# A change to a kernel

A Trainium2 kernel in Tile for eight cores. Each change is traced through the code before it is run; then its result is given, and at the end why.

## The inputs

From the reference program:

~~~python
D_MODEL = 2048
BATCH = 1
SEQ = 512
DEPTH = 1
N_META = 16
CHUNK = 64
BLOCK = 128
PAD = BLOCK - N_META
CONV_W = 4
EPS = 1e-6
NEG = -1e30
DN_HEADS = 6
DN_DK = 128
DN_DV = 128
GLA_HEADS = 5
GLA_DK = 64
GLA_DV = 128
GLA_RANK = 16
GLA_NORMALIZER = 16.0
FOX_HEADS = 5
FOX_D = 128
DN_W = DN_HEADS * DN_DV
DN_KW = DN_HEADS * DN_DK
GLA_KW = GLA_HEADS * GLA_DK
GLA_W = GLA_HEADS * GLA_DV
FOX_W = FOX_HEADS * FOX_D
MIX_W = DN_W + GLA_W + FOX_W
DN_CONV_CH = 2 * DN_KW + DN_W
COL_SIZES = (DN_KW, DN_KW, DN_W, DN_W, DN_HEADS, DN_HEADS,
             GLA_KW, GLA_KW, GLA_W, GLA_W, GLA_RANK,
             FOX_W, FOX_W, FOX_W, FOX_W, FOX_HEADS)
IN_COLS = sum(COL_SIZES)
kernel_name = 'hymba_style_deltanet_gla_fox_hybrid'
_drawn_inputs = setup_float32
def setup_float32(seed: int = 0) -> dict:
    key = jax.random.key(0)
    ks = jax.random.split(key, 16)
    f32 = jnp.float32
    x = jax.random.normal(ks[0], (BATCH, SEQ, D_MODEL), f32)
    meta_tokens = jax.random.normal(ks[1], (N_META, D_MODEL), f32)
    norm_w = 1.0 + 0.02 * jax.random.normal(ks[2], (DEPTH, D_MODEL), f32)
    w_in = jax.random.normal(ks[3], (DEPTH, D_MODEL, IN_COLS), f32) * D_MODEL ** -0.5
    conv_w = jax.random.normal(ks[4], (DEPTH, CONV_W, DN_CONV_CH), f32) * CONV_W ** -0.5
    a_log = jnp.log(jax.random.uniform(ks[5], (DEPTH, DN_HEADS), f32, 1.0, 16.0))
    dt = jnp.exp(jax.random.uniform(ks[6], (DEPTH, DN_HEADS), f32, math.log(1e-3), math.log(1e-1)))
    dt_bias = dt + jnp.log(-jnp.expm1(-dt))
    dn_norm_w = 1.0 + 0.02 * jax.random.normal(ks[7], (DEPTH, DN_DV), f32)
    w_gk2 = jax.random.normal(ks[8], (DEPTH, GLA_RANK, GLA_KW), f32) * GLA_RANK ** -0.5
    b_gk = 0.1 * jax.random.normal(ks[9], (DEPTH, GLA_KW), f32)
    gla_norm_w = 1.0 + 0.02 * jax.random.normal(ks[10], (DEPTH, GLA_DV), f32)
    b_f = 2.0 + 0.5 * jax.random.normal(ks[11], (DEPTH, FOX_HEADS), f32)
    w_out = jax.random.normal(ks[12], (DEPTH, MIX_W, D_MODEL), f32) * (MIX_W ** -0.5) * (2 * DEPTH) ** -0.5
    final_norm_w = 1.0 + 0.02 * jax.random.normal(ks[13], (D_MODEL,), f32)
    return {'x': x, 'meta_tokens': meta_tokens, 'norm_w': norm_w, 'w_in': w_in, 'conv_w': conv_w,
            'a_log': a_log, 'dt_bias': dt_bias, 'dn_norm_w': dn_norm_w, 'w_gk2': w_gk2,
            'b_gk': b_gk, 'gla_norm_w': gla_norm_w, 'b_f': b_f, 'w_out': w_out,
            'final_norm_w': final_norm_w}
def setup_float32(seed=0):
    import zlib
    import numpy as np
    out = dict(_drawn_inputs(seed))
    spreads = {}
    factors = {'norm_w': 4.449,
     'a_log': 4.117,
     'dn_norm_w': 8.0,
     'b_gk': 5.891,
     'gla_norm_w': 8.0,
     'b_f': 4.113,
     'final_norm_w': 2.774}
    for name, (base, spread) in spreads.items():
        noise = np.random.default_rng([zlib.crc32(name.encode()), seed]).standard_normal(out[name].shape)
        drawn = base * np.exp(spread * noise) if base else spread * noise
        out[name] = jnp.asarray(drawn.astype(out[name].dtype))
    for name, factor in factors.items():
        out[name] = (out[name] * factor).astype(out[name].dtype)
    return out
def setup_inputs():
    return {k: jnp.asarray(v).astype(jnp.bfloat16) for k, v in setup_float32(0).items()}
~~~

## The kernel

This version passes the check below. Parts that the changes do not touch are left out, as marked.

~~~python
import concourse.bass as bass
from concourse import mybir
from concourse.replica_groups import get_cc_xor_peer_info
BF = mybir.dt.bfloat16
F32 = mybir.dt.float32
A = mybir.AluOpType
AF = mybir.ActivationFunctionType
GROUPS = [list(range(8))]
NM = 16
T = 528
KT = 16
EPS = 1e-6
C_DQ, C_DK, C_DV, C_DZ, C_DB, C_DA = 0, 768, 1536, 2304, 3072, 3078
C_GQ, C_GK, C_GV, C_GZ, C_GL = 3084, 3404, 3724, 4364, 5004
C_FQ, C_FK, C_FV, C_FZ, C_FF = 5020, 5660, 6300, 6940, 7580
def input_shard_spec():
    return {"w_out": (None, None, ("core_a", "core_b", "hbm"))}
def bc(ap, shape):
    while len(ap.shape) < len(shape):
        ap = ap.unsqueeze(len(ap.shape))
    return ap.to_broadcast(shape)
def dsl(s, n):
    return slice(s, s + n) if isinstance(s, int) else bass.ds(s, n)
def mid_bc(ap, n):
    p, f = ap.shape
    return ap.unsqueeze(1).to_broadcast([p, n, f])
class K:
    def __init__(self, tc, ins, outs):
        self.tc, self.nc, self.ins, self.outs = tc, tc.nc, ins, outs
    def pt(self, tag, shape, dt=F32):
        return self.ps.tile(shape, dt, name=tag, bufs={"p": 2, "g": 2, "d": 3}[tag])
    def m0_init(self, pool):
        nc = self.nc
        self.m0t = self.ps.tile([128, 512], F32, name="m0")
# ... lines 35 to 37 left out
        for _ in range(4):
# ... lines 39 to 46 left out
    def constants(self, pool):
        nc = self.nc
        c = self.c = {}
        def sel(name, dtype, op, pattern_step=-1, base=0, ch=1):
            t = pool.tile([128, 128], dtype, name=name)
            nc.gpsimd.affine_select(
                t[:], c["one_f" if dtype == F32 else "one_b"][:], pattern=[[pattern_step, 128]],
                compare_op=op, fill=0.0, base=base, channel_multiplier=ch)
            c[name] = t
            return t
        for nm, dt in (("one_b", BF), ("one_f", F32)):
            c[nm] = pool.tile([128, 128], dt, name=nm)
            nc.gpsimd.memset(c[nm][:], 1.0)
            sel("id_b" if dt == BF else "id_f", dt, A.is_equal)
# ... lines 61 to 64 left out
        nc.gpsimd.affine_select(sg[:], c["one_f"][:, 0:NM], pattern=[[-8, NM]], compare_op=A.is_ge, fill=0.0, base=0, channel_multiplier=1)
        nc.gpsimd.affine_select(sg[:], sg[:], pattern=[[8, NM]], compare_op=A.is_ge, fill=0.0, base=7, channel_multiplier=-1)
        sel("triu_f", F32, A.is_ge, 1, 0, -1)
        sel("sl_f", F32, A.is_gt)
        sel("sl_b", BF, A.is_gt)
        sel("il_b", BF, A.is_ge)
        sel("iu_b", BF, A.is_ge, 1, 0, -1)
        bd = pool.tile([128, 128], BF, name="bd")
        nc.gpsimd.memset(bd[:], 0.0)
        for b in range(4):
            nc.gpsimd.memset(bd[32 * b:32 * b + 32, 32 * b:32 * b + 32], 1.0)
        c["sld_b"] = pool.tile([128, 128], BF, name="sld_b")
# ... lines 77 to 98 stand in the diff
        self.xnat = xf[:, :, 0:2048]
        self.fin = [xf[:, t, :].rearrange("p (r c) -> p r c", r=8) for t in range(4)]
        raw = self.raw = top.tile([74, 128], BF, name="praw")
        rawn = self.rawn = top.tile([16, 128], BF, name="prawn")
        self.mt = top.tile([NM, 2048], BF, name="mt")
        self.mtf = top.tile([128, 256], BF, name="mtf")
        g = self.gp = top.tile([128, 17], BF, name="gp")
        self.w2all = top.tile([17, 320], BF, name="w2all")
        for c in range(4):
            self.x_dma(c)
        nc.scalar.dma_start(out=rawn[:], in_=ins["norm_w"][0].rearrange("(k p) -> k p", p=128))
# ... lines 110 to 114 left out
    def pool_loads(self):
        nc, ins, g = self.nc, self.ins, self.gp
        for o, n, nm in ((0, 6, "dt_bias"), (6, 6, "a_log"), (12, 5, "b_f")):
            nc.gpsimd.dma_start(out=g[:, o:o + n], in_=ins[nm][0].partition_broadcast(128))
        nc.gpsimd.dma_start(out=self.w2all[0:16, :], in_=ins["w_gk2"][0])
        nc.gpsimd.dma_start(out=self.w2all[16:17, :], in_=ins["b_gk"][:, :])
    def norm_cols(self, pool):
        nc = self.nc
        ps = self.pt("d", [128, 16], BF)
        nc.tensor.transpose(ps[:], self.rawn[:], self.c["id_b"][0:16, 0:16])
        self.nwc = pool.tile([128, 16], F32, name="nwc")
        nc.vector.tensor_copy(self.nwc[:], ps[:])
    def conv_cols(self, pool):
        nc = self.nc
        ps = self.pt("d", [128, 74], BF)
        nc.tensor.transpose(ps[:], self.raw[:], self.c["id_b"][0:74, 0:74])
        self.pc = pool.tile([128, 74], F32, name="pcols")
        nc.vector.tensor_copy(self.pc[:], ps[:])
# ... lines 133 to 139 left out
    def begin(self, pool):
        self.spool = pool
        self.hT = pool.tile([128, KT, T], BF, name="hT")
        self.rb = pool.tile([128, T], F32, name="rb")
# ... lines 144 to 150 left out
    def meta_h(self):
        nc, c = self.nc, self.c
        pmt = self.pt("d", [128, KT, NM], BF)
        for k in range(KT):
            nc.tensor.transpose(pmt[:, k, :], self.mt[:, 128 * k:128 * k + 128], c["id_b"][0:NM, 0:NM])
        nc.vector.tensor_tensor(self.hT[:, :, 0:NM], pmt[:], bc(self.nwc[:, 0:KT], [128, KT, NM]), A.mult)
# ... lines 157 to 161 left out
    def x_block(self, k):
        nc = self.nc
        ps = self.pt("d", [128, 4, 128], BF)
        for t in range(4):
            nc.tensor.transpose(ps[:, t, :], self.xnat[:, t, 128 * k:128 * k + 128], self.c["id_b"][:])
        psv = ps[:].rearrange("p a b -> p (a b)")
        nc.vector.tensor_scalar(self.hT[:, k, NM:T], psv, self.nwc[:, k:k + 1], None, A.mult)
    def x_sumsq(self, h):
        nc = self.nc
        sl = slice(1024 * h, 1024 * h + 1024)
        for t in range(4 - h):
            nc.scalar.activation(self.sqj[1][:], self.xnat[:, t, sl], AF.Square, accum_out=self.ssq[:, t, h:h + 1])
    def rstd(self, wsm, nsm):
        nc, c = self.nc, self.c
        rb = self.rb
        ss = self.sst
        pmm = self.pt("d", [NM, 1])[:]
        nc.tensor.matmul(pmm, c["seg16"][:], self.mss[:], start=True, stop=True)
        nc.scalar.activation(ss[:, 0:4], ss[:, 0:4], AF.Ln, scale=1.0 / 2048, bias=c["eps"][:])
        nc.scalar.activation(ss[0:NM, 4:5], pmm, AF.Ln, scale=1.0 / 2048, bias=c["eps"][0:NM])
        nc.scalar.activation(self.rcol[:, 0:4], ss[:, 0:4], AF.Exp, scale=-0.5)
        nc.scalar.activation(self.rcol[0:NM, 4:5], ss[0:NM, 4:5], AF.Exp, scale=-0.5)
        pr = self.pt("d", [128, 512])
        for t in range(4):
            nc.tensor.matmul(pr[:, 128 * t:128 * t + 128], bc(self.rcol[:, t:t + 1], [128, 128]), c["id_f"][:], start=True, stop=True)
        pm = self.pt("d", [128, NM])[:]
        nc.tensor.matmul(pm, bc(self.rcol[0:NM, 4:5], [NM, 128]), c["id_f"][0:NM, 0:NM], start=True, stop=True)
        nc.scalar.copy(rb[:, NM:T], pr[:])
        nc.scalar.copy(rb[:, 0:NM], pm)
        return self.proj_small_mm(wsm, nsm)
    def wtile(self, pool, name, cols):
        t = pool.tile([128, KT, sum(n for _, n in cols)], BF, name=name)
        return t, cols
    def wpart(self, wt, eng, k0=0, k1=KT):
# ... lines 196 to 198 left out
        for s, n in cols:
            src = w[:, k0:k1, s:s + n] if isinstance(s, int) else w[:, k0:k1, bass.ds(s, n)]
            eng.dma_start(out=t[:, k0:k1, o:o + n], in_=src)
# ... lines 202 to 206 left out
    def hidden(self, pool, wk, wsm, nsm, h=None, hB=None):
        wd = None
        with self.tc.manual_schedule(engines={mybir.EngineType.PE, mybir.EngineType.DVE, mybir.EngineType.Activation}):
            self.begin(pool)
            for k in range(KT):
                self.x_block(k)
                if k % 8 == 7:
                    self.x_sumsq(k // 8)
                if k == 7 and h is not None:
                    self.conv_cols(pool)
                if k == 11:
                    self.meta_h()
            self.meta_sumsq()
            self.sst = pool.tile([128, 5], F32, name="sstot")
            self.nc.vector.tensor_tensor(self.sst[:, 0:4], self.ssq[:, :, 0], self.ssq[:, :, 1], A.add)
            if h is not None:
# ... lines 223 to 230 stand in the diff
    def proj_small_mm(self, wsm, nsm):
        m = self.m0(5 * nsm).rearrange("p (t c) -> p t c", t=5)
        for t in range(5):
            lo = NM + 128 * t if t < 4 else 0
            for k in range(KT):
                self.mm0(m[:, t, :], self.hT[:, k, lo:lo + 128], wsm[:, k, :])
        return m
    def proj_small(self, m, nsm):
        nc = self.nc
        sm = self.spool.tile([128, 5, nsm], F32, name="sm")
        nc.gpsimd.memset(sm[:, 4, :], 0.0)
        nc.vector.tensor_tensor(sm[:, 0:4, :], m[:, 0:4, :], bc(self.rcol[:, 0:4], [128, 4, nsm]), A.mult)
        nc.vector.tensor_scalar(sm[0:NM, 4, :], m[0:NM, 4, :], self.rcol[0:NM, 4:5], None, A.mult)
        return sm
    def proj_T(self, w, meta=True):
        nc = self.nc
        ps = self.pt("p", [128, 512])
        pm = self.m0(NM) if meta else None
        for k in range(KT):
            nc.tensor.matmul(ps[:], w[:, k, :], self.hT[:, k, NM:T], start=k == 0, stop=k == KT - 1)
            if meta:
                self.mm0(pm, w[:, k, :], self.hT[:, k, 0:NM])
        return ps, pm
    def proj_tok(self, w, off, dst):
        nc = self.nc
        ps = self.pt("p", [128, 4, 128])
        pm = self.pt("g", [NM, 128])
        for t in range(5):
            lo, r = (NM + 128 * t, 128) if t < 4 else (0, NM)
            o = ps[:, t, :] if t < 4 else pm[:]
            for k in range(KT):
                nc.tensor.matmul(o, self.hT[:, k, lo:lo + r], w[:, k, off:off + 128],
                                 start=k == 0 and t in (0, 4), stop=k == KT - 1, skip_group_check=True)
        nc.vector.tensor_tensor(dst[:, 0:4, :], ps[:], bc(self.rcol[:, 0:4], [128, 4, 128]), A.mult)
        nc.scalar.activation(dst[0:NM, 4, :], pm[:], AF.Copy, scale=self.rcol[0:NM, 4:5])
    def evict_T(self, dst_m, dst_x, pr):
        nc = self.nc
        ps, pm = pr
        nc.vector.tensor_tensor(dst_x, ps[:], self.rb[:, NM:T], A.mult)
        if dst_m is not None:
            nc.vector.tensor_tensor(dst_m, pm, self.rb[:, 0:NM], A.mult)
    def sigmoid(self, pool, z, n):
        nc = self.nc
        e = pool.tile([128, n], F32, name="silu_e", bufs=2)
        nc.scalar.activation(e[:], z, AF.Exp, scale=-1.0)
        nc.scalar.activation(e[:], e[:], AF.Ln, bias=1.0)
        sg = pool.tile([128, n], BF, name="silu_s", bufs=2)
        nc.scalar.activation(sg[:], e[:], AF.Exp, scale=-1.0)
        return sg
    def zgate(self, pool, w, name):
        nc = self.nc
        pr = self.proj_T(w, meta=False)
        z = pool.tile([128, 512], BF, name="zraw", bufs=2)
        self.evict_T(None, z[:], pr)
# ... lines 285 to 289 left out
    def softplus(self, pool, out, u, shape, tag):
        nc = self.nc
        t = pool.tile(shape, F32, name=tag)
        nc.vector.scalar_tensor_tensor(t[:], u, -1.0, u, A.mult, A.min)
        nc.scalar.activation(t[:], t[:], AF.Exp)
        nc.scalar.activation(t[:], t[:], AF.Ln, bias=1.0)
        nc.vector.scalar_tensor_tensor(out, u, 0.0, t[:], A.max, A.add)
    def out_norm(self, pool, po, wcol, tag, name):
        nc, c = self.nc, self.c
        o2 = pool.tile([128, 512], BF, name="o2")
        nc.scalar.activation(o2[:], po, AF.Square)
        ss = self.pt(tag, [128, 512])
        nc.tensor.matmul(ss[:], c["one_b"][:], o2[:], start=True, stop=True)
        rs = pool.tile([128, 512], F32, name="ors")
        nc.scalar.activation(rs[:], ss[:], AF.Ln, scale=1.0 / 128, bias=c["eps"][:])
        rsb = pool.tile([128, 512], BF, name="orsb")
        nc.scalar.activation(rsb[:], rs[:], AF.Exp, scale=-0.5)
        tt = pool.tile([128, 512], BF, name="on" + name)
        nc.vector.scalar_tensor_tensor(tt[:], po, wcol, rsb[:], A.mult, A.mult)
        return tt
    def dn_pre(self, pool, pr):
        nc = self.nc
        pre = pool.tile([128, 3 + T], BF, name="dnpre", bufs=2)
        nc.vector.memset(pre[:, 0:3], 0.0)
        self.evict_T(pre[:, 3:3 + NM], pre[:, 3 + NM:3 + T], pr)
        return pre
    def dn_conv(self, pool, pre, wd, name, meta=True):
        nc = self.nc
        pc = self.pt("p", [128, 512])
# ... lines 319 to 321 left out
        lo = 0 if meta else NM
        if meta:
            pm = self.m0(NM)
# ... lines 325 to 329 left out
        dst = pool.tile([128, T], BF, name=name)
# ... lines 331 to 363 left out
        E = pool.tile([128, 4, 128], BF, name="dgE")
# ... lines 365 to 373 left out
        nc.vector.tensor_tensor(Em[:], Em[:], c["sl_b"][0:NM, 0:NM], A.mult)
        self.dg = dict(beta=beta, eg=eg, Ei=Ei, Ed=Ed, Eo=Eo, Em=Em)
    def dn_inverse(self, pool, kT):
# ... lines 377 to 379 left out
        PT = lambda dt=F32, n=128: self.pt("d", [128, 4, n], dt)
        k2 = pool.tile([128, T], BF, name="dk2")
# ... lines 382 to 386 left out
        rk = pool.tile([128, 5], F32, name="drk")
# ... lines 388 to 396 left out
        pk = PT()
# ... lines 398 to 409 left out
        def transp(src, name, eng=0, dst=None):
# ... lines 411 to 431 left out
        P, Q = Ud, Ld
        for s in range(4):
            last = s == 3
            pq = mm4(P, Q)
            if not last:
                pp = mm4(Q, P)
            Q = ev(pq, f"dQ{s}", 1)
            if not last:
                P = ev(pp, f"dP{s}", 0)
# ... lines 441 to 460 left out
        P, Q = Um, Lm
        for s in range(3):
            last = s == 2
            pq = mmm(P[:], Q[:])
# ... lines 465 to 467 left out
            if not last:
                P = evm(pp, f"dPm{s}")
            Q = Q2
# ... lines 471 to 475 left out
    def dn_out(self, pool, qT, kT, vT, inv):
# ... lines 477 to 479 left out
        N6, Nm, rk, c1, c2, cw = inv
        PT = lambda dt=F32, n=128: self.pt("d", [128, 4, n], dt)
        def ch(t):
            return slice(NM + 128 * t, NM + 128 * t + 128)
        def transp(src, name, eng=0):
            p = PT(BF)
            for t in range(4):
                nc.tensor.transpose(p[:, t, :], src[:, t, :], idb[:])
            d = pool.tile([128, 4, 128], BF, name=name)
            (nc.vector.tensor_copy if eng == 0 else nc.scalar.copy)(d[:], p[:])
# ... lines 490 to 495 left out
        rq = pool.tile([128, 4], F32, name="drq")
        nc.scalar.activation(rq[:], pn, AF.Ln, bias=c["eps"][:])
        nc.scalar.activation(rq[:], rq[:], AF.Exp, scale=-0.5)
        nc.vector.tensor_scalar(rq[:], rq[:], 128.0 ** -0.5, None, A.mult)
        rqe = pool.tile([128, 4], F32, name="drqe")
        nc.vector.scalar_tensor_tensor(cw[:], c2[:], -1.0, g["eg"][:, 0, :], A.mult, A.mult)
        nc.vector.tensor_tensor(rqe[:], rq[:], g["eg"][:, 0, 0:4], A.mult)
        dq = pool.tile([128, 4, 128], BF, name="ddq")
        for t in range(4):
            nc.gpsimd.tensor_scalar(dq[:, t, :], idb[:], rqe[:, t:t + 1], None, A.mult)
        B4 = lambda col: bc(col, [128, 4, 128])
# ... lines 507 to 513 left out
        Kd = pool.tile([128, 4, 128], BF, name="dKd")
# ... lines 515 to 517 left out
        nc.vector.tensor_tensor(Kd[:], pkt[:], B4(g["eg"][:, 1, 0:4]), A.mult)
# ... lines 519 to 521 left out
        nc.scalar.copy(Qt[:], pqt[:])
        pmt = self.pt("d", [NM, 2, 128], BF)
# ... lines 524 to 526 left out
        Km = pool.tile([NM, 128], BF, name="dKm")
        nc.vector.tensor_scalar(Vm[:], pmt[:, 0, :], c1[0:NM, 4:5], None, A.mult)
        nc.vector.tensor_scalar(Km[:], pmt[:, 1, :], g["eg"][0:NM, 1, 4:5], None, A.mult)
# ... lines 530 to 533 left out
        for t in range(4):
            nc.vector.scalar_tensor_tensor(QK[:, t, :], pqk[:, t, :], rq[:, t:t + 1], g["Ei"][:, t, :], A.mult, A.mult)
        QKT = transp(QK, "dQKT", 1)
        UW = pool.tile([128, 4, 256], BF, name="dUW")
        for hlf in range(2):
            p = self.pt("d", [128, 2, 256], F32)
# ... lines 540 to 542 left out
            (nc.vector.tensor_copy if hlf else nc.scalar.copy)(UW[:, 2 * hlf:2 * hlf + 2, :], p[:])
        pum = self.pt("d", [NM, 128], F32)
        nc.tensor.matmul(pum[:], Nm[:], Vm[:], start=True, stop=True)
        Umv = pool.tile([NM, 128], BF, name="dUmv")
        nc.scalar.copy(Umv[:], pum[:])
        pf = PT()
        for t in range(3):
            nc.tensor.matmul(pf[:, t, :], UW[:, t, 128:256], Kd[:, t, :], start=True, stop=True)
        FT = pool.tile([128, 3, 128], BF, name="dFT")
        nc.scalar.copy(FT[:], pf[:, 0:3, :])
        Sb = pool.tile([128, 4, 128], BF, name="dSb")
        Sf = pool.tile([128, 4, 128], F32, name="dSf")
        ps0 = self.pt("d", [128, 128], F32)
        nc.tensor.matmul(ps0[:], Km[:], Umv[:], start=True, stop=True)
        nc.vector.tensor_copy(Sb[:, 0, :], ps0[:])
        nc.vector.tensor_copy(Sf[:, 0, :], ps0[:])
        for t in range(3):
            p = self.pt("d", [128, 128], F32)
            nc.tensor.matmul(p[:], Kd[:, t, :], UW[:, t, 0:128], start=True, stop=False)
            nc.tensor.matmul(p[:], FT[:, t, :], Sb[:, t, :], start=False, stop=True)
            gl = g["eg"][:, 2, t:t + 1]
            nc.vector.scalar_tensor_tensor(Sb[:, t + 1, :], Sf[:, t, :], gl, p[:], A.mult, A.add)
            if t < 2:
                nc.vector.scalar_tensor_tensor(Sf[:, t + 1, :], Sf[:, t, :], gl, p[:], A.mult, A.add)
        pq_ = PT()
        for t in range(4):
            nc.tensor.matmul(pq_[:, t, :], Qt[:, t, :], dq[:, t, :], start=True, stop=False)
            nc.tensor.matmul(pq_[:, t, :], UW[:, t, 128:256], QKT[:, t, :], start=False, stop=True)
        QE = pool.tile([128, 4, 128], BF, name="dQE")
        nc.scalar.copy(QE[:], pq_[:])
        po = PT()
        for t in range(4):
# ... lines 575 to 678 stand in the diff
        nc.gpsimd.memset(glT[:], 1.0)
        smb = pool.tile([128, 5, 16], BF, name="smb")
        nc.vector.tensor_copy(smb[:], gl)
        pgl = self.pt("g", [16, 4, 128], BF)
        for t in range(4):
            nc.tensor.transpose(pgl[:, t, :], smb[:, t, :], self.c["id_b"][:])
        pgm = self.pt("g", [16, NM], BF)
        nc.tensor.transpose(pgm[:], smb[0:NM, 4, :], self.c["id_b"][0:NM, 0:NM])
        nc.vector.tensor_copy(glT[0:16, NM:T], pgl[:].rearrange("p a b -> p (a b)"))
        nc.vector.tensor_copy(glT[0:16, 0:NM], pgm[:])
        return glT
    def fox(self, pool, qT, kT, vt, ffc, name):
# ... lines 691 to 694 left out
        self.softplus(pool, lf[:], u[:], [128, 5], "fut")
        m16 = pool.tile([128, 1], F32, name="fm16")
        nc.gpsimd.affine_select(m16[:], c["one_f"][:, 0:1], pattern=[[0, 1]], compare_op=A.is_ge,
                                fill=0.0, base=NM - 1, channel_multiplier=-1)
        nc.vector.tensor_tensor(lf[:, 4:5], lf[:, 4:5], m16[:], A.mult)
        pt = self.m0(5)
        self.mm0(pt, c["one_f"][:], lf[:])
        tot = pool.tile([128, 5], F32, name="ftot")
        nc.vector.tensor_copy(tot[:], pt)
        off = pool.tile([128, 4], F32, name="foff")
        nc.vector.tensor_copy(off[:, 0:1], tot[:, 4:5])
        for t in range(3):
            nc.vector.tensor_tensor(off[:, t + 1:t + 2], off[:, t:t + 1], tot[:, t:t + 1], A.add)
# ... lines 708 to 710 left out
        Cb = pool.tile([128, T], F32, name="fCb")
        pcb = self.pt("d", [128, 4, 128], F32)
        for t in range(4):
            nc.tensor.matmul(pcb[:, t, :], c["one_f"][:], tl[:, t, :], start=True, stop=True)
        for t in range(4):
            nc.vector.tensor_scalar(Cb[:, NM + 128 * t:NM + 128 * t + 128], pcb[:, t, :], off[:, t:t + 1], None, A.add)
        pcm = self.m0(NM)
        self.mm0(pcm, c["one_f"][:], tl[:, 4, 0:NM])
        nc.vector.tensor_copy(Cb[:, 0:NM], pcm)
        pl = [self.pt("d", [128, 512]) for _ in range(3)]
        place = ((0, 0), (1, 0), (0, 128), (2, 0))
        p1, p2 = [], []
        for t in range(4):
# ... lines 724 to 728 left out
            nc.tensor.matmul(p[:, nx - 128:nx], c["id_b"][:], c["neg"][:], start=False, stop=True, skip_group_check=True)
# ... lines 730 to 734 left out
        for t in range(4):
            nx = 128 * (t + 1)
            L = pool.tile([128, NM + nx], F32, name=f"fL{t}")
            nc.vector.tensor_tensor(L[:, 0:NM], p2[t], Cb[:, 0:NM], A.add)
            nc.vector.tensor_tensor(L[:, NM:NM + nx], p1[t], Cb[:, NM:NM + nx], A.add)
# ... lines 740 to 745 left out
        for t in range(4):
# ... lines 747 to 749 left out
            nc.scalar.activation(Pb[:], Ls[t][:], AF.Exp, bias=mxs[t][:], accum_out=sm[:])
            nc.vector.reciprocal(sm[:], sm[:])
            dg = pool.tile([128, 128], BF, name=f"fdg{t}")
            nc.vector.tensor_scalar(dg[:], c["id_b"][:], sm[:], None, A.mult)
            Ps.append(Pb)
            dgs.append(dg)
        pTm = self.pt("g", [NM, 4, 128], F32)
# ... lines 757 to 760 left out
        for t in range(4):
            pT = self.pt("d", [128, 4, 128], F32)
            for j in range(t + 1):
                nc.tensor.matmul(pT[:, j, :], Ps[t][:, NM + 128 * j:NM + 128 * j + 128], dgs[t][:], start=True, stop=True)
            PT = pool.tile([128, t + 1, 128], BF, name=f"fPT{t}")
            (nc.scalar.copy if t % 2 else nc.vector.tensor_copy)(PT[:], pT[:, 0:t + 1, :])
            PTs.append(PT)
        nc.vector.tensor_copy(PTm[:], pTm[:])
        po = self.pt("g", [128, 4, 128], F32)
        for t in range(4):
            nc.tensor.matmul(po[:, t, :], vt[0:NM, 4, :], PTm[:, t, :], start=True, stop=False)
            for j in range(t + 1):
                nc.tensor.matmul(po[:, t, :], vt[:, j, :], PTs[t][:, j, :], start=False, stop=j == t)
        on = pool.tile([128, 512], BF, name="on" + name)
        nc.scalar.copy(on[:], po[:].rearrange("p a b -> p (a b)"))
        return on
    def arm(self, slotA, slotB, pid):
        with self.tc.sbuf_pool(name="arm", bufs=1) as pool, self.tc.psum_pool(name="psum", bufs=1) as ps:
            self.ps = ps
            (self.arm_dn if slotA[0] == "dn" else self.arm_fox)(pool, slotA[1], slotB[0], slotB[1])
            self.tail_loads(pid)
    def conv_diag(self, pool, h, part, name, eng):
        wd = pool.tile([128, 4, 128], BF, name=name)
        for i in range(4):
            eng.tensor_scalar(wd[:, i, :], self.c["id_b"][:], self.pc[:, dsl(h + (18 * i + 6 * part), 1)], None, A.mult)
        return wd
    def arm_dn(self, pool, hA, kB, hB):
        nc, ins = self.nc, self.ins
        gla = kB == "gla"
# ... lines 790 to 793 left out
        gcols = [(C_GL, 16)] if gla else [(C_FF, 5)]
# ... lines 795 to 797 left out
        wq = self.wload(pool, "w_q", [(hA * 128 + C_DQ, 128)], w_eng)
        if gla:
            wB = [self.wload(pool, "w_qk", [(hB * 64 + C_GQ, 64), (hB * 64 + C_GK, 64)], w_eng)]
        else:
            wB = [self.wload(pool, "w_" + n + "B", [(hB * 128 + o, 128)], w_eng) for n, o in (("k", C_FK), ("q", C_FQ))]
        wvB = self.wload(pool, "w_vB", [(hB * 128 + (C_GV if gla else C_FV), 128)], w_eng)
        wzA = self.wload(pool, "w_zA", [(hA * 128 + C_DZ, 128)], w_eng)
        wzB = self.wload(pool, "w_zB", [(hB * 128 + (C_GZ if gla else C_FZ), 128)], w_eng)
        kpr, wd, m = self.hidden(pool, wk[0], wsm, nsm, hA, hB if gla else None)
        kpre = self.dn_pre(pool, kpr)
# ... lines 808 to 815 stand in the diff
        self.dn_gates(pool, sm[:, :, 0:12], hA, dt_c, al_c)
        inv = self.dn_inverse(pool, kT)
        vT = self.dn_conv(pool, self.dn_pre(pool, self.proj_T(wv)), wd[1], "dvT")
        qT = self.dn_conv(pool, self.dn_pre(pool, self.proj_T(wq)), wd[2], "dqT", meta=False)
        po = self.dn_out(pool, qT, kT, vT, inv)
        onA = self.out_norm(pool, po, self.hw[:, 0:1], "d", "A")
# ... lines 822 to 830 stand in the diff
            self.proj_tok(wvB, 0, vt)
            ff = pool.tile([128, 5], F32, name="ffB")
            nc.vector.tensor_scalar(ff[:], sm[:, :, 12 + hB], self.gpf[:, 12 + hB:13 + hB], None, A.add)
            onB = self.fox(pool, q, k, vt, ff[:], "B")
        zA = self.zgate(pool, wzA, "szA")
        nc.vector.tensor_tensor(self.og[0][:], onA[:], zA[:], A.mult)
        zB = self.zgate(pool, wzB, "szB")
        nc.vector.tensor_tensor(self.og[1][:], onB[:], zB[:], A.mult)
    def arm_fox(self, pool, hA, kB, hB):
        nc, ins = self.nc, self.ins
# ... lines 841 to 847 left out
        wkB = self.wload(pool, "w_kB", [(hB * 128 + C_FK, 128)], w_eng)
        wqB = self.wload(pool, "w_qB", [(hB * 128 + C_FQ, 128)], w_eng)
        wz = self.wload(pool, "w_z", [(hA * 128 + C_FZ, 256)], w_eng)
        self.const_fox(pool)
        kpr, _, m = self.hidden(pool, wkA[0], wsm, 5)
        sm = self.proj_small(m, 5)
        kA, qA = self.fox_kq(pool, [kpr, self.proj_T(wqA)], "A")
        vt = [pool.tile([128, 5, 128], BF, name=f"vt{i}") for i in range(2)]
        ffs = []
        for i, h in enumerate((hA, hB)):
            f = pool.tile([128, 5], F32, name=f"ff{i}")
            nc.vector.tensor_scalar(f[:], sm[:, :, dsl(h, 1)].rearrange("p t c -> p (t c)"), self.gpf[:, dsl(h + 12, 1)], None, A.add)
            ffs.append(f)
        self.proj_tok(wv, 0, vt[0])
        onA = self.fox(pool, qA, kA, vt[0], ffs[0][:], "A")
        kBt, qBt = self.fox_kq(pool, [self.proj_T(wkB), self.proj_T(wqB)], "B")
        self.proj_tok(wv, 128, vt[1])
        onB = self.fox(pool, qBt, kBt, vt[1], ffs[1][:], "B")
# ... lines 866 to 869 left out
    def const_fox(self, pool):
# ... lines 871 to 873 left out
        nc.gpsimd.affine_select(neg[:], neg[:], pattern=[[-1, 128]], compare_op=A.is_ge,
                                fill=-1e30, base=0, channel_multiplier=1)
    def fox_kq(self, pool, prs, sfx):
        nc = self.nc
        kT = pool.tile([128, T], BF, name="fkT" + sfx)
        qT = pool.tile([128, 512], BF, name="fqT" + sfx)
        self.evict_T(kT[:, 0:NM], kT[:, NM:T], prs[0])
        nc.vector.scalar_tensor_tensor(qT[:], prs[1][0][:], 128.0 ** -0.5, self.rb[:, NM:T], A.mult, A.mult)
        return kT, qT
    def tail_loads(self, pid):
        nc, ins = self.nc, self.ins
        wo, xres, fwb = self.wo, self.xres, self.fwb
        w = ins["w_out"][0]
        rb = lambda r0, n: w[r0:r0 + 128 * n, :].rearrange("(r p) c -> p r c", p=128)
        wov = wo[:].rearrange("p (r a) c -> p r a c", a=2)
        e = nc.sync
        e.dma_start(out=wov[:, 0:6, 0, :], in_=rb(0, 6))
        e.dma_start(out=wov[:, 0:5, 1, :], in_=rb(768, 5))
        e.dma_start(out=wov[:, 5, 1, :], in_=w[1408:1536, :])
        e.dma_start(out=wov[:, 6:8, :, :].rearrange("p r a c -> p (r a) c"), in_=rb(1536, 4))
        e.dma_start(out=xres[:], in_=ins["x"][0].rearrange("(t p) c -> p t c", p=128)[:, :, bass.ds(pid * 256, 256)])
        e.dma_start(out=fwb[:], in_=ins["final_norm_w"][bass.ds(pid * 256, 256)].partition_broadcast(128))
    def within(self, v, lo, hi):
        return self.nc.s_assert_within(v, lo, hi, skip_runtime_bounds_check_because="the arm's tc.If on the core index implies it")
    def run(self):
        nc, tc, ins, outs = self.nc, self.tc, self.ins, self.outs
        pid = nc.partition_id()
        nc.scalar.preload_act_table_set("natural_log_exp_and_others")
        with tc.sbuf_pool(name="top", bufs=1) as top:
# ... lines 903 to 910 left out
            with tc.If(pid < 5) as c1:
                h = self.within(pid, 0, 4)
                self.arm(("dn", h), ("gla", h), pid)
# ... lines 914 to 930 left out
        nc, tc, outs = self.nc, self.tc, self.outs
# ... lines 932 to 980 left out
~~~

## The check

Each version is built for the chip and then run in the instruction-level simulator with its race detector on. The run must end, and the outputs must be finite and agree with the reference within bounds. A version can fail by a data race, a semaphore race, a deadlock, NaN or inf, wrong values, a read of memory that it has not written, or a refusal by the build. The simulator fills memory that was never written with NaN and refuses most reads of bytes that still belong to an earlier tile. Tile gives a tile its slot at its first write; tiles of one tag take their slots in the order in which the code first writes them, while other ready work may be reordered; a deadlock over slots is found when the kernel is built.

## Change 1, to the kernel above

~~~diff
--- before.py
+++ after.py
@@ -77,22 +77,6 @@
         c["slo_b"] = pool.tile([128, 128], BF, name="slo_b")
         nc.gpsimd.tensor_tensor(c["sld_b"][:], c["sl_b"][:], bd[:], A.mult)
         nc.gpsimd.tensor_tensor(c["slo_b"][:], c["sl_b"][:], c["sld_b"][:], A.subtract)
-    def const_gla(self, pool):
-        nc, c = self.nc, self.c
-        rk = c["rk"] = pool.tile([128, 320], BF, name="rk")
-        rq = c["rq"] = pool.tile([128, 258], BF, name="rq")
-        iu = c["iu_b"]
-        off = 0
-        for b in range(4):
-            n = 32 * (b + 1)
-            mid = 32 * b + 15
-            mcol = iu[:, mid:mid + 1]
-            nc.gpsimd.tensor_tensor(rk[:, off:off + n], bc(mcol, [128, n]), iu[:, 0:n], A.subtract)
-            nc.gpsimd.tensor_tensor(rq[:, 32 * b:32 * b + 32], iu[:, 32 * b:32 * b + 32], bc(mcol, [128, 32]), A.subtract)
-            off += n
-        nc.gpsimd.tensor_copy(rq[:, 128:256], iu[:])
-        nc.gpsimd.tensor_copy(rq[:, 256:257], iu[:, 127:128])
-        nc.gpsimd.tensor_tensor(rq[:, 257:258], iu[:, 127:128], iu[:, 111:112], A.subtract)
     def static_loads(self, top):
         nc, ins = self.nc, self.ins
         xf = top.tile([128, 4, 2304], BF, name="xfin")
@@ -223,8 +207,9 @@
                 wd = [self.conv_diag(pool, h, p, f"wd{p}", e) for p, e in ((1, self.nc.vector), (2, self.nc.gpsimd), (0, self.nc.gpsimd))]
             self.param_late(pool)
             if hB is not None:
-                self.w2 = pool.tile([17, 64], BF, name="w2")
-                self.nc.vector.tensor_copy(self.w2[:], self.w2all[:, dsl(hB * 64, 64)])
+                self.w2 = pool.tile([17, 128], BF, name="w2")
+                for i in range(2):
+                    self.nc.vector.tensor_copy(self.w2[:, 64 * i:64 * i + 64], self.w2all[:, dsl(hB * 64, 64)])
             pr = self.proj_T(wk)
             m = self.rstd(wsm, nsm)
         return pr, wd, m
@@ -575,104 +560,125 @@
             nc.tensor.matmul(po[:, t, :], UW[:, t, 0:128], QKT[:, t, :], start=True, stop=False)
             nc.tensor.matmul(po[:, t, :], Sb[:, t, :], QE[:, t, :], start=False, stop=True)
         return po[:].rearrange("p a b -> p (a b)")
-    def gla(self, pool, q, k, vt, glT, w2):
+    def gla_gates(self, pool, glT):
         nc, c = self.nc, self.c
-        pg = self.pt("g", [128, 5, 64], F32)
-        for t in range(4):
-            nc.tensor.matmul(pg[:, t, :], glT[:, NM + 128 * t:NM + 128 * t + 128], w2[:], start=True, stop=True)
-        nc.tensor.matmul(pg[0:NM, 4, :], glT[:, 0:NM], w2[:], start=True, stop=True)
-        u = pool.tile([128, 5, 64], F32, name="glu")
-        nc.gpsimd.memset(u[:, 4, :], 0.0)
-        nc.vector.tensor_scalar(u[:, 0:4, :], pg[:, 0:4, :], -1.0, None, A.mult)
-        nc.vector.tensor_scalar(u[0:NM, 4, :], pg[0:NM, 4, :], -1.0, None, A.mult)
-        lg = pool.tile([128, 5, 64], F32, name="glg")
-        self.softplus(pool, lg[:], u[:], [128, 5, 64], "glt")
-        nc.vector.tensor_scalar(lg[:], lg[:], -1.0 / 16.0, None, A.mult)
-        hi = pool.tile([128, 5, 64], BF, name="glhi")
-        lo = pool.tile([128, 5, 64], BF, name="gllo")
-        nc.vector.tensor_copy(hi[:], lg[:])
-        nc.vector.tensor_tensor(lo[:], lg[:], hi[:], A.subtract)
-        Kt = pool.tile([64, 4, 320], BF, name="gKt")
-        Qx = pool.tile([64, 4, 256], BF, name="gQx")
-        gl = pool.tile([64, 4, 2], F32, name="ggl")
-        ln8 = pool.tile([64, 1], F32, name="gln8")
+        px = self.pt("g", [128, 512])
+        nc.tensor.matmul(px[:], self.w2[:], glT[:, NM:T], start=True, stop=True)
+        pxm = self.pt("g", [128, NM])
+        nc.tensor.matmul(pxm[:], self.w2[:], glT[:, 0:NM], start=True, stop=True)
+        halves = ((slice(0, 64), slice(0, 256), px), (slice(64, 128), slice(0, 256), px), (slice(0, 128), slice(256, 256 + NM), pxm))
+        src = lambda i: px[0:64, 0:256] if i == 0 else px[64:128, 256:512] if i == 1 else pxm[:]
+        e = pool.tile([128, 256 + NM], F32, name="gle")
+        ls = pool.tile([128, 256 + NM], F32, name="gls")
+        for i, (p, f, _) in enumerate(halves):
+            nc.scalar.activation(ls[p, f], src(i), AF.Abs)
+        nc.scalar.activation(e[:], ls[:], AF.Exp, scale=-1.0)
+        nc.scalar.activation(e[:], e[:], AF.Ln, bias=1.0)
+        for i, (p, f, _) in enumerate(halves):
+            nc.vector.scalar_tensor_tensor(ls[p, f], src(i), 0.0, e[p, f], A.min, A.subtract)
+        G = pool.tile([128, 256 + NM], F32, name="glG")
+        for o, n in ((0, 128), (128, 128), (256, NM)):
+            nc.vector.tensor_tensor_scan(G[:, o:o + n], c["one_f"][:, 0:n], ls[:, o:o + n], 0.0, A.mult, A.add)
+        G2 = G[:, 0:256].rearrange("p (c i) -> p c i", c=2)
+        dk = pool.tile([128, 2, 320], F32, name="gdk")
+        off = 0
+        for b in range(4):
+            n = 32 * (b + 1)
+            nc.vector.tensor_tensor(dk[:, :, off:off + n], G2[:, :, 32 * b + 15:32 * b + 16].to_broadcast([128, 2, n]), G2[:, :, 0:n], A.subtract)
+            off += n
+        G8 = G[:, 0:256].rearrange("p (c i) -> p c i", c=8)
+        dq = pool.tile([128, 8, 32], F32, name="gdq")
+        nc.vector.tensor_tensor(dq[:], G8, G8[:, :, 15:16].to_broadcast([128, 8, 32]), A.subtract)
+        dl = pool.tile([128, 2, 2], F32, name="gdl")
+        nc.vector.tensor_copy(dl[:, :, 0:1], G2[:, :, 127:128])
+        nc.vector.tensor_tensor(dl[:, :, 1:2], G2[:, :, 127:128], G2[:, :, 111:112], A.subtract)
+        dm = pool.tile([128, NM], F32, name="gdm")
+        nc.vector.tensor_scalar(dm[:], G[:, 256:256 + NM], -1.0, G[:, 255 + NM:256 + NM], A.mult, A.add)
+        ln8 = pool.tile([128, 1], F32, name="gln8")
         nc.gpsimd.memset(ln8[:], -2.0794415416798357)
-        for t in range(4):
-            pk = self.pt("g", [64, 320], F32)
-            pq = self.pt("g", [64, 258], F32)
-            for p, r in ((pk, c["rk"]), (pq, c["rq"])):
-                nc.tensor.matmul(p[:], hi[:, t, :], r[:], start=True, stop=False)
-                nc.tensor.matmul(p[:], lo[:, t, :], r[:], start=False, stop=True)
-            ek = pool.tile([64, 320], BF, name="gek", bufs=2)
-            eq = pool.tile([64, 256], BF, name="geq", bufs=2)
-            nc.scalar.activation(ek[:], pk[:], AF.Exp)
-            nc.scalar.activation(eq[:], pq[:, 0:256], AF.Exp, bias=ln8[:])
-            nc.scalar.activation(gl[:, t, :], pq[:, 256:258], AF.Exp)
-            base = NM + 128 * t
-            off = 0
-            for b in range(4):
-                n = 32 * (b + 1)
-                nc.vector.tensor_tensor(Kt[:, t, off:off + n], k[:, base:base + n], ek[:, off:off + n], A.mult)
-                off += n
-            nc.vector.tensor_tensor(Qx[:, t, 0:128], q[:, 128 * t:128 * t + 128], eq[:, 0:128], A.mult)
-            nc.vector.tensor_tensor(Qx[:, t, 128:256], q[:, 128 * t:128 * t + 128], eq[:, 128:256], A.mult)
+        ek = pool.tile([128, 2, 320], BF, name="gek")
+        eq = pool.tile([128, 2, 256], BF, name="geq")
+        gl = pool.tile([128, 2, 2], F32, name="ggl")
+        em = pool.tile([128, NM], BF, name="gem")
+        nc.scalar.activation(ek[:], dk[:], AF.Exp, scale=1.0 / 16)
+        nc.scalar.activation(eq[:, 0, :], dq[:].rearrange("p c i -> p (c i)"), AF.Exp, scale=1.0 / 16, bias=ln8[:])
+        nc.scalar.activation(eq[:, 1, :], G[:, 0:256], AF.Exp, scale=1.0 / 16, bias=ln8[:])
+        nc.scalar.activation(gl[:], dl[:], AF.Exp, scale=1.0 / 16)
+        nc.scalar.activation(em[:], dm[:], AF.Exp, scale=1.0 / 16)
+        return ek, eq, gl, em
+    def gla_ops(self, pool, pr, gates):
+        nc = self.nc
+        ek, eq, gl, em = gates
+        ps, pm = pr
+        rb = self.rb
+        q = pool.tile([128, 256], BF, name="gq")
+        k = pool.tile([128, 256], BF, name="gk")
+        km = pool.tile([64, NM], BF, name="gkm")
+        for dst, r in ((q, 0), (k, 64)):
+            for h in range(2):
+                nc.vector.tensor_tensor(dst[64 * h:64 * h + 64, :], ps[r:r + 64, 256 * h:256 * h + 256],
+                                        rb[r:r + 64, NM + 256 * h:NM + 256 * h + 256], A.mult)
+        nc.vector.tensor_tensor(km[:], pm[64:128, :], rb[64:128, 0:NM], A.mult)
+        nc.vector.tensor_tensor(km[:], km[:], em[0:64, :], A.mult)
+        Kt = pool.tile([128, 2, 320], BF, name="gKt")
+        Qx = pool.tile([128, 2, 256], BF, name="gQx")
+        k2 = k[:].rearrange("p (c i) -> p c i", c=2)
+        off = 0
+        for b in range(4):
+            n = 32 * (b + 1)
+            nc.vector.tensor_tensor(Kt[:, :, off:off + n], k2[:, :, 0:n], ek[:, :, off:off + n], A.mult)
+            off += n
+        for i in range(2):
+            nc.vector.tensor_tensor(Qx[:, i, :], q[:], eq[:, i, :], A.mult)
+        return Kt, Qx, km
+    def gla(self, pool, ops, gl, vt):
+        nc, c = self.nc, self.c
+        Kt, Qx, km = ops
+        ph = lambda t: slice(64 * (t // 2), 64 * (t // 2) + 64)
         aT = pool.tile([128, 4, 128], BF, name="gaT")
         nc.gpsimd.memset(aT[:], 0.0)
         pa = self.pt("g", [128, 4, 128], F32)
-        for t in range(4):
-            off = 0
-            for b in range(4):
-                n = 32 * (b + 1)
-                nc.tensor.matmul(pa[0:n, t, 32 * b:32 * b + 32], Kt[:, t, off:off + n],
-                                 Qx[:, t, 32 * b:32 * b + 32], start=True, stop=True)
-                off += n
+        off = 0
+        for b in range(4):
+            n = 32 * (b + 1)
+            cs = slice(32 * b, 32 * b + 32)
+            for t in range(4):
+                nc.tensor.matmul(pa[0:n, t, cs], Kt[ph(t), t % 2, off:off + n],
+                                 Qx[ph(t), 0, 128 * (t % 2) + 32 * b:128 * (t % 2) + 32 * b + 32], start=True, stop=True)
+            off += n
         for b in range(4):
             n = 32 * (b + 1)
             cs = slice(32 * b, 32 * b + 32)
             nc.vector.tensor_tensor(aT[0:n, :, cs], pa[0:n, :, cs], mid_bc(c["iu_b"][0:n, cs], 4), A.mult)
-        pkd = self.pt("g", [128, 4, 64], BF)
-        for t in range(3):
-            nc.tensor.transpose(pkd[:, t, :], Kt[:, t, 192:320], c["id_b"][0:64, 0:64])
-        Kd = pool.tile([128, 3, 64], BF, name="gKd")
-        nc.scalar.copy(Kd[:], pkd[:, 0:3, :])
-        pm_ = self.pt("g", [64, NM], F32)
-        nc.tensor.matmul(pm_[:], hi[0:NM, 4, :], c["sl_b"][0:NM, 0:NM], start=True, stop=False)
-        nc.tensor.matmul(pm_[:], lo[0:NM, 4, :], c["sl_b"][0:NM, 0:NM], start=False, stop=True)
-        em = pool.tile([64, NM], BF, name="gem")
-        nc.scalar.activation(em[:], pm_[:], AF.Exp)
-        km = pool.tile([64, NM], BF, name="gkm")
-        nc.vector.tensor_tensor(km[:], k[:, 0:NM], em[:], A.mult)
+        pkd = self.pt("g", [128, 2, 128], BF)
+        for i in range(2):
+            nc.tensor.transpose(pkd[:, i, :], Kt[:, i, 192:320], c["id_b"][:])
+        Kd = pool.tile([128, 2, 128], BF, name="gKd")
+        nc.scalar.copy(Kd[:], pkd[:])
         pkm = self.pt("g", [NM, 64], BF)
         nc.tensor.transpose(pkm[:], km[:], c["id_b"][0:64, 0:64])
         Km = pool.tile([NM, 64], BF, name="gKm")
         nc.scalar.copy(Km[:], pkm[:])
-        pS = self.pt("g", [64, 4, 128], F32)
-        nc.tensor.matmul(pS[:, 0, :], Km[:], vt[0:NM, 4, :], start=True, stop=True)
+        pS = self.pt("g", [128, 4, 128], F32)
+        nc.tensor.matmul(pS[0:64, 0, :], Km[:], vt[0:NM, 4, :], start=True, stop=True)
         for t in range(3):
-            nc.tensor.matmul(pS[:, t + 1, :], Kd[:, t, :], vt[:, t, :], start=True, stop=True)
-        Gs = pool.tile([64, 4, 128], F32, name="gGs")
-        nc.vector.tensor_copy(Gs[:, 0, :], pS[:, 0, :])
+            nc.tensor.matmul(pS[:, t + 1, :], Kd[:, t % 2, :], vt[:, t, :], start=True, stop=True)
+        Gs = pool.tile([128, 4, 128], F32, name="gGs")
+        Sf = pool.tile([128, 3, 128], F32, name="gSf")
+        Sb = pool.tile([128, 4, 128], BF, name="gSb")
+        nc.vector.tensor_copy(Sb[0:64, 0, :], pS[0:64, 0, :])
+        nc.vector.tensor_copy(Sf[0:64, 0, :], pS[0:64, 0, :])
         for t in range(3):
-            nc.vector.tensor_scalar(Gs[:, t + 1, :], pS[:, t + 1, :], gl[:, t, 1:2], None, A.mult)
-        Sb = pool.tile([64, 4, 128], BF, name="gSb")
-        nc.vector.tensor_copy(Sb[:, 0, :], Gs[:, 0, :])
-        for t in range(3):
-            nc.vector.scalar_tensor_tensor(Gs[:, t + 1, :], Gs[:, t, :], gl[:, t, 0:1], Gs[:, t + 1, :], A.mult, A.add)
-            nc.vector.tensor_copy(Sb[:, t + 1, :], Gs[:, t + 1, :])
+            p, po_ = ph(t), ph(t + 1)
+            nc.vector.tensor_scalar(Gs[p, t, :], pS[p, t + 1, :], gl[p, t % 2, 1:2], None, A.mult)
+            if t < 2:
+                nc.vector.scalar_tensor_tensor(Sf[po_, t + 1, :], Sf[p, t, :], gl[p, t % 2, 0:1], Gs[p, t, :], A.mult, A.add)
+            nc.vector.scalar_tensor_tensor(Sb[po_, t + 1, :], Sf[p, t, :], gl[p, t % 2, 0:1], Gs[p, t, :], A.mult, A.add)
         po = self.pt("g", [128, 4, 128], F32)
         for t in range(4):
             nc.tensor.matmul(po[:, t, :], vt[:, t, :], aT[:, t, :], start=True, stop=False)
-            nc.tensor.matmul(po[:, t, :], Sb[:, t, :], Qx[:, t, 128:256], start=False, stop=True)
+            nc.tensor.matmul(po[:, t, :], Sb[ph(t), t, :], Qx[ph(t), 1, 128 * (t % 2):128 * (t % 2) + 128], start=False, stop=True)
         return po[:].rearrange("p a b -> p (a b)")
-    def gla_qk(self, pool, pr):
-        nc = self.nc
-        ps, pm = pr
-        q = pool.tile([64, 512], BF, name="gq")
-        k = pool.tile([64, T], BF, name="gk")
-        nc.vector.tensor_tensor(q[:], ps[0:64, :], self.rb[0:64, NM:T], A.mult)
-        nc.vector.tensor_tensor(k[:, NM:T], ps[64:128, :], self.rb[64:128, NM:T], A.mult)
-        nc.vector.tensor_tensor(k[:, 0:NM], pm[64:128, :], self.rb[64:128, 0:NM], A.mult)
-        return q, k
     def gla_glT(self, pool, gl):
         nc = self.nc
         glT = pool.tile([17, T], BF, name="glT")
@@ -808,8 +814,7 @@
         kT = self.dn_conv(pool, kpre, wd[0], "dkT")
         sm = self.proj_small(m, nsm)
         if gla:
-            self.const_gla(pool)
-            w2 = self.w2
+            pass
         else:
             self.const_fox(pool)
         dt_c, al_c = self.gpf[:, dsl(hA, 1)], self.gpf[:, dsl(hA + 6, 1)]
@@ -822,9 +827,10 @@
         vt = pool.tile([128, 5, 128], BF, name="vtB")
         if gla:
             glT = self.gla_glT(pool, sm[:, :, 12:28])
-            q, k = self.gla_qk(pool, self.proj_T(wB[0]))
+            gates = self.gla_gates(pool, glT)
+            ops = self.gla_ops(pool, self.proj_T(wB[0]), gates)
             self.proj_tok(wvB, 0, vt)
-            po = self.gla(pool, q, k, vt, glT, w2)
+            po = self.gla(pool, ops, gates[2], vt)
             onB = self.out_norm(pool, po, self.hw[:, 1:2], "g", "B")
         else:
             k, q = self.fox_kq(pool, [self.proj_T(w) for w in wB], "B")
~~~

### Trace

1. Hunks in order.
- `const_gla` is removed, and with it `c["rk"]` and `c["rq"]`.
- `hidden`: `w2` grows from [17,64] to [17,128] and is filled by two copies of one 64-column slice.
- `gla` becomes `gla_gates`, `gla_ops` and a new `gla`. Two token halves now lie on partitions 0-63 and 64-127. PSUM tag "g" (2 slots) and new SBUF names are touched.
- `gla_qk` is removed.
- `arm_dn`: the call of `const_gla` and the local `w2` go, and the call sequence changes.

2. Do the removed names leave a reader behind? `c["rk"]` and `c["rq"]` were read only in the old `gla`. The new code reads `self.w2`, written in `hidden` for `i` = 0 (columns 0-63) and `i` = 1 (64-127), with `hB` non-None in the gla arm. `c["one_f"]`, `c["iu_b"]` and `c["id_b"]` come from `constants`. No reader is orphaned.

3. Gate projection. `matmul(px[:], self.w2[:], glT[:, NM:T])` has K=17, M=128, N=512, which is one fp32 bank; both operands are bf16 at partition 0. Rows 64-127 duplicate rows 0-63 because the columns of `w2` are duplicated. `pxm` is [128,16]. The two fill the two "g" slots, and `pgl` and `pgm` before them were drained by the copies in `gla_glT`. The last readers of `px` and `pxm` are the `scalar_tensor_tensor` calls, so the next "g" tile (`pm` in `proj_tok`) can be placed. The slots make no cycle.

4. Is `ls` fully written before `e` reads all of it? The three pieces are p 0-63 × f 0-255, p 64-127 × f 0-255, and p 0-127 × f 256-271. Their union is [128,272], the whole tile. `src(1)` is `px[64:128, 256:512]`, so the upper half holds tokens 256-511. Each piece keeps its partitions.

5. Gate arithmetic. `ls` = |x|, `e` = ln(1+exp(-|x|)), then `ls` = min(x,0) - e, which is log-sigmoid. The old path formed -softplus(-x)/16, the same value once the later `scale=1.0 / 16` applies. The scan computes 1·state + ls over 0-127, 128-255 and 256-271, each from 0.0. Its two SBUF inputs both start at partition 0.

6. Differences by index. For b=0, n=32 and mid=15; for b=1, n=64 and mid=47; for b=3, n=128, mid=111 and offset 192. `dk` = G[mid]-G[j], which matches the removed `iu` column subtraction. `dq` uses column 15 of each 32-block, so the mids are 15, 47, 79 and 111. `dl` is G127 and G127-G111. `dm` = -G+G[271], the sum over later meta tokens, matching the old `sl_b` product. `ln8` is [128,1] and set by memset. The largest positive exponent spans 16 steps divided by 16, so overflow is not in sight.

7. `gla_ops`. h=0, r=0 writes `q[0:64]` from `ps[0:64, 0:256]`. h=1, r=64 writes `k[64:128]` from `ps[64:128, 256:512]`. In each call the PSUM input and the `rb` input start at the same partition, and there is only one PSUM tensor input. The removed `gla_qk` shifted rows the same way in one direction; q at h=1 shifts 0 to 64. The operands each carry their own start address, so this is consistent. `km` takes rows 64-127 of `pm` and `rb` into 0-63, then is multiplied by `em[0:64]`. All of `k`, `q` and `km` are filled.

8. Chunk mapping. Chunk t is half t//2, index t%2, and `ph(t)` gives 0:64 for t=0,1 and 64:128 for t=2,3. `Kt[ph(t), t % 2, ...]` and the `Qx` column offset 128*(t%2) agree with that. The numbers come out right.

9. The scores into `pa`. This is the first place where matmuls contract over partitions starting at 64. `pa = self.pt("g", [128, 4, 128], F32)` is 2048 bytes a partition, exactly one bank. With b=0, n=32:
- t=0: operands at 0:64, writes `pa[0:32, 0, 0:32]`.
- t=1: operands at 0:64, writes `pa[0:32, 1, 0:32]`.
- t=2: operands at 64:128, writes `pa[0:32, 2, 0:32]`.
- t=3: operands at 64:128, writes `pa[0:32, 3, 0:32]`.

Then b=1, t=0 returns to 0:64. So adjacent instructions switch between the row tile at 0 and the row tile at 64, all into one bank and quadrant 0.

10. Is anything ordering t=1 against t=2? The Trainium skill on TensorE says the row position comes from the operands' SBUF start partition, and that matmuls in different row groups run concurrently, starting about 4 ns apart. The skill on PSUM says different row tiles may not access one bank at the same time, that software must synchronise them, and that such writes raise a collision or give wrong sums. Between two TensorE instructions Tile supplies queue order only, and its protection explicitly leaves out two TensorE writes from different row tiles into one bank. No line here puts another engine's wait between them: `Kt` and `Qx` are complete before the loop, and the first reader of `pa` is the masked copy after it. Disjoint columns do not help, since the bank is what collides.

11. Count the crossings: per b, t=1 to t=2, and t=3 to t=0 of the next b. That makes four of the first kind and three of the second. For b=3, M is 128 and N is 32, so the same holds over all quadrants. In the old code every one of these matmuls had operands at 0:64, so the exposure is new.

12. Remaining places. `pS`: `Kd[:, t % 2, :]` is the transpose of both halves, so the rows of half t//2 in `pS[p, t+1]` are the valid ones. Those matmuls have K=128, or K=16 at partition 0, so no second row tile appears there.

13. State chain. t=0 writes Sf[0:64,1] and Sb[0:64,1]. t=1 reads rows 0:64 and writes Sf[64:128,2] and Sb[64:128,2]. t=2 reads Sf[64:128,2] and writes Sb[64:128,3]. `Sf` has 3 planes and the highest index used is 2. Every read follows a write.

14. `po`: each t issues a K=128 matmul on `vt` and then a K=64 one at `ph(t)`. Going from t=1 to t=2 the order is rows 0-63, full array, rows 64-127, so a full-height matmul lies between the two row tiles.

15. SBUF: the new fp32 tiles replace `glu`, `glg`, `glt`, the doubled `gek`/`geq`, `rk` and `rq`, so growth is small.

16. Weighing. The arithmetic and the indices hold, and no slot cycle or unwritten read was found. A fault is in `pa`: back-to-back TensorE writes from row tiles 0 and 64 into one bank, with nothing between them, on every schedule. The forecast is a PSUM bank conflict reported as a race at the t=1 to t=2 step. The doubt is whether the detector models two TensorE row tiles; if it does not, the values would come out right.

Verdict before the run: it fails with a data race (chance of passing: 40 in 100).

### Result

The version failed with a data race.

~~~text
concourse.bass_interp.WorkerRaceCondition: Worker process crashed during simulation: 1 (exit code 1), 2 (exit code 1), 3 (exit code 1), 4 (exit code 1), 5 (exit code 1)
Worker 1 raised bass_rust.PsumBankConflict: PSUM bank conflict (core 0): PE WRITE(g_1217) and the earlier PE WRITE(g_1217) both use PSUM bank 7, partitions 0-31, and nothing orders them: the earlier instruction is PE instruction #1166 and engine PE is only synchronized with PE instructions through #1132. PSUM collision: two Tensor Engine matmuls from different row tiles (stationary operands at SBUF partitions 0 and 64, tiling mode 64x32) write the same PSUM bank quadrant (partitions 0-31 and 0-31) without ordering. The PE array runs different row tiles of one tiling mode concurrently; on trn2  [cut]
Prior Instruction I-1219 :  PE Matmult out=[dt.float32@g_1217_set+128:[[512, 32], [1, 32]]] in=[dt.bfloat16@gQx_1124_set+128:[[512, 64], [1, 32]], dt.bfloat16@gKt_1123_set+320:[[640, 64], [1, 32]]] start_tensor_calc=True stop_tensor_calc=True tile_size=(64, 32) tile_position=(0, 0) ldweights=False  layer=timed_kernel
Current Instruction I-1220 :  PE Matmult out=[dt.float32@g_1217_set+256:[[512, 32], [1, 32]]] in=[dt.bfloat16@gQx_1124_set+32768:[[512, 64], [1, 32]], dt.bfloat16@gKt_1123_set+40960:[[640, 64], [1, 32]]] start_tensor_calc=True stop_tensor_calc=True tile_size=(64, 32) tile_position=(64, 0) ldweights=False  layer=timed_kernel
Prior Instruction Traceback:
File "kernel.py", line 986, in kernel
K(tc, ins, outs).run()
File "kernel.py", line 919, in run
self.arm(("dn", h), ("gla", h), pid)
File "kernel.py", line 786, in arm
(self.arm_dn if slotA[0] == "dn" else self.arm_fox)(pool, slotA[1], slotB[0], slotB[1])
File "kernel.py", line 833, in arm_dn
E
~~~

## Trying a fix

Step 10 found this. I-1219 (`g_1217` +128, `tile_position=(0, 0)`) is b=0, t=1; I-1220 (+256, `(64, 0)`) is t=2. Both write bank 7, partitions 0-31. Each half needs its own `pa` bank; `po` mixes the same row tiles (step 14). The message is cut.

~~~diff
--- before.py
+++ after.py
@@ -638,5 +638,5 @@
         aT = pool.tile([128, 4, 128], BF, name="gaT")
         nc.gpsimd.memset(aT[:], 0.0)
-        pa = self.pt("g", [128, 4, 128], F32)
+        pa = [self.pt("g", [128, 2, 128], F32) for _ in range(2)]
         off = 0
         for b in range(4):
@@ -644,5 +644,5 @@
             cs = slice(32 * b, 32 * b + 32)
             for t in range(4):
-                nc.tensor.matmul(pa[0:n, t, cs], Kt[ph(t), t % 2, off:off + n],
+                nc.tensor.matmul(pa[t // 2][0:n, t % 2, cs], Kt[ph(t), t % 2, off:off + n],
                                  Qx[ph(t), 0, 128 * (t % 2) + 32 * b:128 * (t % 2) + 32 * b + 32], start=True, stop=True)
             off += n
@@ -650,5 +650,6 @@
             n = 32 * (b + 1)
             cs = slice(32 * b, 32 * b + 32)
-            nc.vector.tensor_tensor(aT[0:n, :, cs], pa[0:n, :, cs], mid_bc(c["iu_b"][0:n, cs], 4), A.mult)
+            for h in range(2):
+                nc.vector.tensor_tensor(aT[0:n, 2 * h:2 * h + 2, cs], pa[h][0:n, :, cs], mid_bc(c["iu_b"][0:n, cs], 2), A.mult)
         pkd = self.pt("g", [128, 2, 128], BF)
         for i in range(2):
@@ -667,4 +668,5 @@
         Sf = pool.tile([128, 3, 128], F32, name="gSf")
         Sb = pool.tile([128, 4, 128], BF, name="gSb")
+        nc.gpsimd.memset(Sb[:], 0.0)
         nc.vector.tensor_copy(Sb[0:64, 0, :], pS[0:64, 0, :])
         nc.vector.tensor_copy(Sf[0:64, 0, :], pS[0:64, 0, :])
@@ -678,5 +680,5 @@
         for t in range(4):
             nc.tensor.matmul(po[:, t, :], vt[:, t, :], aT[:, t, :], start=True, stop=False)
-            nc.tensor.matmul(po[:, t, :], Sb[ph(t), t, :], Qx[ph(t), 1, 128 * (t % 2):128 * (t % 2) + 128], start=False, stop=True)
+            nc.tensor.matmul(po[:, t, :], Sb[:, t, :], Qx[:, 1, 128 * (t % 2):128 * (t % 2) + 128], start=False, stop=True)
         return po[:].rearrange("p a b -> p (a b)")
     def gla_glT(self, pool, gl):
~~~

Each `pa` tile now receives one row tile only, in its own bank. In `po` the zeroed half of `Sb` lets every product contract over 128 rows, and the other half of `Qx` is finite. The two `pa` tiles fill both "g" slots; `pkd` waits only for the masked copies, so no cycle forms. SBUF does not grow. The remaining doubt is a value fault that the race hid. Chance of passing: 88 in 100.

The patched version passed the check.

The run confirms that one row tile per `pa` bank passes, with the values intact. It was not run on a chip, and no run tested the `po` hunk alone. This cures the fault. "Each half needs its own `pa` bank" is too strong: contraction over all 128 rows with one half zeroed, as in `po`, would also do. Given up: `pkd` can no longer hold a slot beside the live scores, and `po` loses its half-height contraction.

## Why change 1 failed

The deciding rule is on the Trainium skill's PSUM page: different row tiles must not write one bank at the same time, and software must order them. Before the change `Kt` had 64 partitions, so every score matmul used row tile 0.

Hardware would be expected to report this pair too: that page measured error 1004 at four or more fp32 columns per matmul in one tiling mode, and each matmul here has 32.

The trace in hindsight. The forecast was right. Steps 9 and 10 decided it, and both hold.

The result settles step 16's doubt whether the detector models TensorE row tiles. It reports only the first crossing. Step 11's three returns from t=3 to t=0 also change M, for example 32 to 64 after b=0, so the message's "one tiling mode" does not settle that return; it was not run alone. Step 14's `po`, where a full-height matmul intervenes, was not run alone either; the patched version removes its row tiles. The values that the race had hidden agree with the reference in the patched version. Step 6's overflow judgement was an estimate without sums. Step 15 expected a small growth of SBUF. Summed from the printed shapes before padding, the changed tiles shrink by about 0.9 KB a partition; this had no part in the failure.

To carry over. When a change makes matmul operands start at different SBUF partitions, as 0 and 64 here, list consecutive matmuls by operand start partition and output bank. Two row tiles of one mode writing one bank quadrant need an ordering that TensorE queue order does not give, even for disjoint columns.
